# A change to a kernel

A Trainium2 kernel in raw Bass for eight cores. Each change is traced through the code before it is run; then its result is given, and at the end why.

## The inputs

From the reference program:

~~~python
D_MODEL = 1024
BATCH = 8
SEQ = 2048
DEPTH = 1
HEAD_DIM = 64
DIL_CONFIGS = ((128, 1), (512, 4), (2048, 16))
DIL_HEADS = 8
DIL_WIDTH = DIL_HEADS * HEAD_DIM
DIL_BLOCK = 64
NA_HEADS = 8
NA_WIDTH = NA_HEADS * HEAD_DIM
NA_ROWS_MAX = 8
NA_COLS = 16
GRID_W = 64
MEM_LEN = 256
MEM_HEADS = 4
MEM_HEAD_DIM = 128
MEM_WIDTH = MEM_HEADS * MEM_HEAD_DIM
ROPE_THETA = 500000.0
ROPE_DIM = HEAD_DIM // 4
N_BRANCH = 3
BRANCH_WIDTH = 512
EPS = 1e-6
NEG = -1e30
kernel_name = 'hybrid_dilated_neighbourhood_memory_block'
def setup_inputs(seed: int = 0) -> dict:
    key = jax.random.key(seed)
    ks = jax.random.split(key, 14)
    f32 = jnp.float32
    n_in = int(sum(_in_sizes()))
    def nrm(k, shape, scale):
        return jax.random.normal(k, shape, f32) * scale
    return {
        'x': nrm(ks[0], (BATCH, SEQ, D_MODEL), 1.0),
        'mem': nrm(ks[1], (BATCH, MEM_LEN, D_MODEL), 1.0),
        'pre_norm': 1.0 + nrm(ks[2], (DEPTH, D_MODEL), 0.05),
        'w_in': nrm(ks[3], (DEPTH, D_MODEL, n_in), D_MODEL ** -0.5),
        'merge_bias': nrm(ks[4], (DEPTH, N_BRANCH, D_MODEL), 0.1),
        'na_rpb': nrm(ks[5], (DEPTH, NA_HEADS, 2 * NA_ROWS_MAX - 1, 2 * NA_COLS - 1), 0.1),
        'mem_norm': 1.0 + nrm(ks[6], (DEPTH, D_MODEL), 0.05),
        'w_mem_kv': nrm(ks[7], (DEPTH, D_MODEL, 2 * MEM_WIDTH), D_MODEL ** -0.5),
        'w_branch_a': nrm(ks[8], (DEPTH, BRANCH_WIDTH, D_MODEL), BRANCH_WIDTH ** -0.5),
        'w_branch_b': nrm(ks[9], (DEPTH, BRANCH_WIDTH, D_MODEL), BRANCH_WIDTH ** -0.5),
        'w_branch_c': nrm(ks[10], (DEPTH, BRANCH_WIDTH, D_MODEL), BRANCH_WIDTH ** -0.5),
        'w_out': nrm(ks[11], (DEPTH, D_MODEL, D_MODEL), D_MODEL ** -0.5),
        'post_norm': 1.0 + nrm(ks[12], (DEPTH, D_MODEL), 0.05),
    }
~~~

## The kernel

This version passes the check below. Parts that the changes do not touch are left out, as marked.

~~~python
import numpy as np
import ml_dtypes
import concourse.bass as bass
import concourse.mybir as mybir
from concourse.bass_utils import run_bass_kernel_spmd
F32 = mybir.dt.float32
BF16 = mybir.dt.bfloat16
AF = mybir.ActivationFunctionType
ALU = mybir.AluOpType
S = 2048
D = 1024
NIN = 11264
DILS = (1, 4, 16)
OFF_B = 4608
# ... lines 15 to 22 left out
NW = 8
NX = 8
NXO = 6
# ... lines 26 to 31 stand in the diff
DENSE = (4, 5, 6, 7)
MPAIR = ((4, 5), (6, 7), (2, 3), (0, 1))
# ... lines 34 to 61 left out
def band_steps(g):
    dil = DILS[g]
    L = S // dil
    nb = L // 128
# ... lines 66 to 75 left out
    for r in range(dil):
        for j0 in range(0, nb, 2):
            st = []
            for j in (j0, j0 + 1):
# ... lines 80 to 82 left out
                q0 = r * L + lo
# ... lines 84 to 91 left out
class Once:
# ... lines 93 to 95 left out
    def wait_ge(self, sem, value):
        if value > self.passed.get(id(sem), 0):
            self.engine.wait_ge(sem, value)
            self.passed[id(sem)] = value
class Plan:
    def __init__(self):
        self.jobs = []
# ... lines 103 to 109 stand in the diff
        self.idx = {}
        self.issued = 0
        self.free = list(range(NW))
        self.freed = {s: ("dg", 0) for s in range(NW)}
        self.uses = {s: 0 for s in range(NW)}
# ... lines 115 to 121 stand in the diff
        self.qk_ready = {}
        self.qk_free = {}
        self.nd_free = (0, 0)
    def count(self, what, by=1):
        self.n[what] = self.n.get(what, 0) + by
        return self.n[what]
    def now(self, what):
        return self.n.get(what, 0)
    def add(self, kind, **at):
        at["kind"] = kind
        self.jobs.append(at)
        return at
    def turn(self, what, n):
        v = self.ring.get(what, 0)
        self.ring[what] = v + 1
        return v % n
    def later(self, slots, f):
        self.waiting.append([slots, f])
# ... lines 140 to 144 left out
    def bank(self, hold=False):
        while True:
            b = DENSE[self.bank_ring % len(DENSE)]
            self.bank_ring += 1
            if b not in self.held:
                break
        if hold:
            self.held.add(b)
        return b
    def allow(self, limit, after=None):
        self.limit = limit
        self.issue(after)
    def issue(self, after=None):
# ... lines 158 to 164 left out
    def weights(self, name):
        j = self.idx[name]
        assert j < self.issued, (name, j, self.issued)
        return dict(spec=j, slot=self.slot[j], loaded=self.loaded[j])
# ... lines 169 to 173 left out
def build():
    nc = bass.Bass("TRN2", target_bir_lowering=False)
    def din(name, shape, dt=F32):
        return nc.dram_tensor(name, list(shape), dt, kind="ExternalInput").ap()
# ... lines 178 to 184 left out
    g_mem = din("g_mem", [128, D])
# ... lines 186 to 194 left out
    def sb(name, shape, dt):
        return nc.sbuf_tensor(name, list(shape), dt).__enter__()
# ... lines 197 to 206 left out
    twos = sb("twos", [128, 128], BF16)
# ... lines 208 to 212 left out
    pt = sb("pt", [128, NPB, 1024], BF16)
    ps = [pt[:, i, :].rearrange("p (h x) -> p h x", h=2) for i in range(NPB)]
    maskA = sb("maskA", [128, 2, 512], BF16)
# ... lines 216 to 251 stand in the diff
    sqd = [at(32768 + 2048 * i, 2048, BF16) for i in range(2)]
    stat2 = stat[:, :, :].rearrange("p a b -> p (a b)")
    def sem(name):
        return nc.semaphore(name).__enter__()
    c_sem = {k: sem("d_" + k) for k in ("ident", "mb", "gpre", "rope0", "rope1", "gmem", "mask", "gpost")}
    s_set = sem("consts_set")
    s_x = [sem("x_loaded%d" % i) for i in range(NX)]
    s_w = [sem("w_loaded%d" % i) for i in range(NW)]
# ... lines 260 to 266 stand in the diff
        "x_squared", "x_root", "x_rstd", "x_normed", "x_transposed", "hT_by_act", "hT_by_dve"))
    S_ = {k: sem(k) for k in ("dg", "aev", "dev", "pa", "sc", "exp", "mask", "pv", "ae", "de", "arec", "frec", "rm",
                              "rot", "eb", "mg", "mb", "sig", "tt", "uu", "y")}
    s_dg, s_aev, s_dev, s_pa = S_["dg"], S_["aev"], S_["dev"], S_["pa"]
    s_sc, s_exp, s_mask, s_pv = S_["sc"], S_["exp"], S_["mask"], S_["pv"]
    s_ae, s_de, s_arec, s_frec, s_rm, s_rot, s_eb = (S_[k] for k in ("ae", "de", "arec", "frec", "rm", "rot", "eb"))
    s_mg, s_mb, s_sig, s_tt, s_uu, s_y = (S_[k] for k in ("mg", "mb", "sig", "tt", "uu", "y"))
    s_o, s_ss, s_ors, s_ord, s_on, s_fin = (sem(k) for k in (
        "o_done", "o_squared", "o_root", "o_rstd", "o_scaled", "o_final"))
    s_fx = [sem("fx_loaded%d" % i) for i in range(NXO)]
    s_out = [sem("out_stored%d" % i) for i in range(NON)]
    P = Plan()
    def spec(name, ap, nch):
        P.idx[name] = len(P.specs)
        P.specs.append((ap, nch))
    def spec_in(name, c0):
        spec(name, w_in[:, c0:c0 + 256], 8)
    for hf in range(2):
# ... lines 285 to 292 stand in the diff
    spec_in("B0k", OFF_B + 512)
    spec("KM1", w_mem[:, 256:512], 8)
# ... lines 295 to 305 left out
    for nh in range(2):
# ... lines 307 to 311 left out
    for nh in range(2):
        for i in range(2):
            spec("WO%d%d" % (nh, i), w_out[512 * i:512 * i + 512, 512 * nh:512 * nh + 512], 4)
# ... lines 315 to 328 stand in the diff
            if u == 0:
                st["j"] = group_start("v", wname, True, slot=slot, kp=kp, tok=[])
            j = st["j"]
# ... lines 332 to 341 left out
    def v_halves(pi, kp):
        hf, g = pi // 3, AORD[pi // 3][pi % 3]
        dil = DILS[g]
        nbt = S // dil // 128
        st = {}
# ... lines 347 to 353 left out
    def v_group(pi, kp):
        l = v_halves(pi, kp)
        return lambda: (l[0](), l[1]())
    def vB_group(hf, kp):
        st = {}
        l = [v_half("B%dv" % hf, hf, kp, u, (128 * (2 * kp + u), 1), (0, 16), kp == 7, st) for u in range(2)]
        return lambda: (l[0](), l[1]())
    def qk_group(w, which, tb):
        if w < 12:
            hf, g, jj = subs[w]
            wname, dil = "A%d%d%s" % (hf, g, "qk"[which]), DILS[g]
# ... lines 365 to 371 stand in the diff
            P.add("ev", j=j)
            if jj == 1 and tb == 3:
                P.release(wname)
        return f
    rot_of = [None, None]
# ... lines 377 to 385 stand in the diff
        return r
    def rope_chain(w, which, d1=2, d2=3):
# ... lines 388 to 394 left out
    def qk_groups(w, which):
        l = [qk_group(w, which, tb) for tb in range(4)]
        if w < 12:
            l[3] = both(l[3], rope_chain(w, which))
        return l
    def km_chunk(hp):
        def f():
            j = group_start("km", "KM%d" % hp, hp=hp)
            P.add("mm", j=j, u=0, tiles=None)
            group_done(j, aev=True)
            P.n["km%d" % hp] = j["aev"]
            P.n["mem_dg"] = j["dg"]
            P.add("ev", j=j)
            P.release("KM%d" % hp)
        return f
    def vm_chunk(mt):
        def f():
            j = group_start("vm", "VM0", mt=mt, w2=P.weights("VM1"))
            P.add("mm", j=j, u=0, tiles=None)
            group_done(j, aev=True)
            P.n["vm"] = j["aev"]
            P.n["mem_dg"] = j["dg"]
            P.add("ev", j=j)
            if mt == 1:
                P.release("VM0")
                P.release("VM1")
        return f
    def gate_chunk(kind, jp, tb):
        wname = "G%s%d" % (kind, jp // 2)
        def f():
# ... lines 425 to 431 stand in the diff
                j["pa"] = P.n["z_pa%d" % tb] = P.count("pa")
                j["za"] = P.now("za%d" % jp)
                P.gt_free[j["i"]] = (j["dev"], j["pa"])
# ... lines 435 to 443 left out
    def cq_chunk(h, tb):
        wname = "CQ%d" % (h // 2)
# ... lines 446 to 462 left out
    def bias_piece(pair, n):
        k = P.count("eb")
        P.add("bias", pair=pair, w0=NP * (n // 2), w1=(NP, NE)[n // 2], h=n % 2, i=(k - 1) % 2, use=(k + 1) // 2,
              mask=P.now("mask_of%d" % (pair - 2)))
        bias_load()
    def a_final(hf, jj):
# ... lines 469 to 471 left out
        P.later(1, lambda: P.add("arec", j=r))
        def prods():
# ... lines 474 to 481 stand in the diff
            pend_pv.pop(0)()
    def step(**a_):
        j = dict(n=P.count("sc"), ip=P.turn("p", NPB), **a_)
        j["pfree"] = P.p_free[j["ip"]]
        return j
    def att_items(w):
        hf, g, jj = subs[w]
# ... lines 489 to 491 left out
        dil = DILS[g]
        steps, blocks, mi = band_steps(g)
        segs_of = {}
        for si, st in enumerate(steps):
# ... lines 496 to 499 left out
        for bi, lst in segs_of.items():
            for (si, ti) in lst:
                tgt = si
                if bi > 0 and si == max(v_[0] for v_ in segs_of[bi - 1]) and dil == 1:
                    tgt = si + 1
                pv_steps[tgt].append((bi, si, ti))
# ... lines 506 to 514 stand in the diff
                j["mask"] = P.count("mask")
                P.add("mask", j=j)
            return mask
# ... lines 518 to 551 left out
    def run_window(w, dense):
        s_part, pv_part, nslots, n_pv = att_items(w)
        done = 0
        for n in range(nslots):
            drain_pv(1)
            mask = s_part(n)
# ... lines 558 to 570 left out
    vh = [v_halves(0, kp) for kp in range(8)]
    late = []
    def evict_later(f):
        def g():
            n = len(P.jobs)
            f()
# ... lines 577 to 630 stand in the diff
            for n in range(4):
                dense.insert(2 * n + 6, lambda n=n: bias_piece(0, n))
        run_window(w, dense)
# ... lines 634 to 649 stand in the diff
        def prod():
# ... lines 651 to 659 stand in the diff
        items = []
# ... lines 661 to 668 stand in the diff
                    P.add("maskB", j=j)
                def pv():
                    n = P.count("pv")
                    tiles = {t // 2 for (t, _, _, _, _) in st}
                    P.add("pvB", j=j, si=si, last=si == len(steps) - 1, hf=hf, jj=jj, nd=P.nd_free, pv=n,
                          need_v=max(P.v_ready[hf, t] for t in tiles))
# ... lines 675 to 680 left out
    def c_item(h, tb):
        def item():
            i = (4 * h + tb) % 4
            j = step(h=h, i=i, need=max(qc_ready[i], P.now("km%d" % (h // 2))))
            qc_free[i] = j["n"]
# ... lines 686 to 709 stand in the diff
            for n, item in enumerate(items):
                drain_pv(1)
                mask, pv = item()
# ... lines 713 to 716 left out
                goal = (n + 1) * len(dense) // len(items)
                while done < goal:
# ... lines 719 to 725 stand in the diff
                n = 0
                for b in range(3):
                    n = P.count("mg")
                    P.count("mb")
                    if n in (2, 3):
                        drain_pv(3 - n)
                    if n == 8:
                        P.add("wbload")
                    if n == 16:
                        P.add("oload")
# ... lines 736 to 742 stand in the diff
                        P.release("WB%d" % b, "mb")
                    P.tick()
                P.add("msum", nch=4 * nh + nc4, tb=tb, n=n // 3)
    for k in ("pv", "pa", "ae", "de"):
        end[k] = P.now(k)
    wo = [[P.weights("WO%d%d" % (nh, i)) for i in range(2)] for nh in range(2)]
    def tensor_program(nc_):
        pe = Once(nc_.tensor)
        e = nc_.tensor
        def weights(w):
# ... lines 753 to 758 stand in the diff
                pe.wait_ge(s_htd, (t0 + n) // 2)
        for a in P.jobs:
            kind = a["kind"]
            if kind == "xtrans":
                tt = a["tt"]
                pe.wait_ge(c_sem["ident"], 16)
# ... lines 765 to 771 left out
                m.then_inc(s_tr, 1)
# ... lines 773 to 780 stand in the diff
                    tokens_ready(*a["tiles"])
# ... lines 782 to 798 left out
                elif g == "vm":
                    mt = j["mt"]
# ... lines 801 to 812 left out
            elif kind == "score":
                j = a["j"]
                pe.wait_ge(s_hta, 9)
# ... lines 816 to 827 stand in the diff
                pe.wait_ge(s_mask, a["need_m"])
                pe.wait_ge(s_ae, a["nd"][0])
                pe.wait_ge(s_de, a["nd"][1])
                pe.wait_ge(s_set, 2)
                vA, jj = vAs[a["vslot"]], a["jj"]
# ... lines 833 to 838 left out
                m.then_inc(s_pv, 1)
            elif kind == "scoreB":
# ... lines 841 to 853 stand in the diff
                pe.wait_ge(s_aev, a["need_v"])
                pe.wait_ge(s_mask, j["mask"])
                pe.wait_ge(s_ae, a["nd"][0])
                pe.wait_ge(s_de, a["nd"][1])
                st = j["st"]
# ... lines 859 to 865 left out
                m.then_inc(s_pv, 1)
            elif kind == "scoreC":
                j = a["j"]
                pe.wait_ge(s_exp, j["n"] - 1)
                pe.wait_ge(s_aev, j["need"])
                for mt in range(2):
                    m = e.matmul(bank(SB + mt), lhsT=kmT[:, j["h"], mt * 128:(mt + 1) * 128], rhs=qcs[j["i"]],
                                 start=True, stop=True)
# ... lines 874 to 896 stand in the diff
                    pe.wait_ge(s_ae, end["ae"])
                    pe.wait_ge(s_de, end["de"])
# ... lines 899 to 908 left out
                if a["wb"]:
                    wb = weights(a["wb"])
                else:
                    pe.wait_ge(s_wb, 48)
                    wb = wbs[b]
# ... lines 914 to 917 left out
        for tt in range(16):
# ... lines 919 to 932 left out
        b0 = MPAIR[tt % 4][0]
        return psall[:, b0 * 512:(b0 + 2) * 512]
    def scalar_program(nc_):
# ... lines 936 to 939 left out
        for a in P.jobs:
# ... lines 941 to 952 left out
            elif kind == "xtrans" and a["tt"] % 2 == 0:
                tt = a["tt"]
                dst = hT[:, :, tt * 128:(tt + 1) * 128] if tt < 16 else memT[:, :, (tt - 16) * 128:(tt - 15) * 128]
                act.wait_ge(s_tr, tt + 1)
                e.activation(out=dst, in_=bank(SB).bitcast(BF16).rearrange("p (c t) -> p c t", c=8),
                             func=AF.Copy).then_inc(s_hta, 1)
            elif kind == "ev":
# ... lines 960 to 962 left out
                if g == "v":
                    act.wait_ge(s_pv, j["vfree"])
                    e.activation(out=vAs[j["slot"]][:, 2 * j["kp"]:2 * j["kp"] + 2, :],
# ... lines 966 to 974 stand in the diff
                        nm = 512 // dil
                        dst = dst.rearrange("p (r m) -> p r m", r=dil)[:, :, tb * nm:(tb + 1) * nm]
                        o = o.rearrange("p (m r) -> p r m", r=dil)
                    e.activation(out=dst, in_=o, func=AF.Copy).then_inc(s_aev, 1)
                elif g == "km":
                    e.activation(out=kmT[:, 2 * j["hp"]:2 * j["hp"] + 2, :], in_=o.rearrange("p (u n) -> p u n", u=2),
                                 func=AF.Copy).then_inc(s_aev, 1)
                elif g == "vm":
                    e.activation(out=vm[:, j["mt"], :], in_=o, func=AF.Copy).then_inc(s_aev, 1)
                elif g in ("gateA", "gateB", "gateC"):
                    act.wait_ge(s_dev, j["free"][0])
                    act.wait_ge(s_pa, j["free"][1])
                    act.wait_ge(s_rot, 24)
                    e.activation(out=gts[j["i"]], in_=o, func=AF.Tanh, scale=0.5).then_inc(s_aev, 1)
# ... lines 989 to 1001 left out
            elif kind == "acc" and a["j"]["first"]:
                r = a["j"]
                act.wait_ge(s_norm, 18)
                act.wait_ge(s_pv, r["pv"])
                act.wait_ge(s_pa, r["acc_pa"])
                for acc, bk in ((accn, NB), (accd, DB)):
                    av, bv = block_views(acc, bk, r)
                    e.activation(out=av, in_=bv, func=AF.Copy).then_inc(s_ae, 1)
            elif kind == "bias":
                act.wait_ge(s_rp[a["i"]], 16 * a["use"])
                act.wait_ge(s_rot, 24)
                act.wait_ge(s_mask, a["mask"])
# ... lines 1014 to 1016 left out
            elif kind == "fin":
                r = a["j"]
# ... lines 1019 to 1025 stand in the diff
                act.wait_ge(s_mg, n)
                if n > 4:
# ... lines 1028 to 1031 left out
        for tt in range(16):
# ... lines 1033 to 1044 left out
        bi, b0, bw, dil, jj = r["bi"], r["b0"], r["bw"], r["dil"], r["jj"]
# ... lines 1046 to 1051 left out
    def vector_program(nc_):
# ... lines 1053 to 1056 left out
        for a in P.jobs:
# ... lines 1058 to 1101 left out
                dve.wait_ge(c_sem["mask"], 16)
# ... lines 1103 to 1118 left out
            elif kind == "maskB":
                j = a["j"]
                pair = j["pair"]
                dve.wait_ge(s_exp, j["n"])
                dve.wait_ge(s_eb, 4 * pair + 4)
# ... lines 1124 to 1126 left out
                m.then_inc(s_mask, 1)
            elif kind == "fin":
                r = a["j"]
                dve.wait_ge(s_pv, r["pv"])
# ... lines 1131 to 1137 stand in the diff
                dve.wait_ge(s_fden[r["i"]], r["den_n"])
                e.reciprocal(out=c, in_=c).then_inc(s_frec, 1)
            elif kind == "merge":
# ... lines 1141 to 1143 left out
                if n > 4:
                    m_, b_ = (n - 5) // 3, (n - 5) % 3
                    dve.wait_ge(s_uu if b_ < 2 else s_y, m_ + 1)
                e.tensor_tensor(out=tts[(n - 1) % 4], in0=bank(MPAIR[(n - 1) % 4][1]), in1=sgs[(n - 1) % 4],
                                op=ALU.mult).then_inc(s_tt, 1)
        dve.wait_ge(s_mg, 96)
        dve.wait_ge(c_sem["gpost"], 16)
# ... lines 1151 to 1165 left out
        for tt in range(16):
            scale_and_add(tt)
    def pool_program(nc_):
        pool = Once(nc_.gpsimd)
        e = nc_.gpsimd
        for a in P.jobs:
# ... lines 1172 to 1195 left out
            elif kind == "fprod":
                r = a["j"]
                pool.wait_ge(s_fback[r["i"]], r["back_n"])
                pool.wait_ge(s_de, r["de"])
                z = (zb if r["zkind"] == "B" else zc)[:, r["zj"], r["tb"] * 512:(r["tb"] + 1) * 512]
                e.tensor_tensor(out=z, in0=tN[r["i"]], in1=dS[r["i"]], op=ALU.mult).then_inc(s_pa, 1)
            elif kind == "wbload":
                pool.wait_ge(s_mask, end["mask"])
                pool.wait_ge(s_pa, end["pa"])
                pool.wait_ge(s_dev, end["dev"])
# ... lines 1206 to 1208 left out
            elif kind == "msum":
                n, sl = a["n"], slice(a["tb"] * 512, (a["tb"] + 1) * 512)
                pool.wait_ge(s_tt, 3 * n - 1)
# ... lines 1212 to 1222 stand in the diff
        e = nc_.sync
        for a in P.jobs:
            kind = a["kind"]
            if kind == "xload":
                tt, i = a["tt"], a["tt"] % NX
                if tt >= NX:
                    sp.wait_ge(s_norm, tt - NX + 1)
                src = x[tt * 128:(tt + 1) * 128, :] if tt < 16 else mem[(tt - 16) * 128:(tt - 15) * 128, :]
                e.dma_start(out=xss[i], in_=src).then_inc(s_x[i], 16)
# ... lines 1232 to 1254 stand in the diff
                    e.dma_start(out=Rs[o:o + 32, :], in_=src[o + 8:o + 16, :]).then_inc(s_gat[i], 16)
# ... lines 1256 to 1269 stand in the diff
                r = a["j"]
                sp.wait_ge(s_de, r["de"])
# ... lines 1272 to 1282 stand in the diff
                                ).then_inc(s_aback, 16)
            elif kind == "biasload":
                i = a["i"]
                sp.wait_ge(s_rot, 24)
                if a["k"] > 2:
                    sp.wait_ge(s_eb, a["k"] - 2)
                e.dma_start(out=rps[i][:, 0:64 * (a["w1"] - a["w0"])],
                            in_=rpbg[:, a["h"], 64 * a["w0"]:64 * a["w1"]]).then_inc(s_rp[i], 16)
            elif kind == "fden":
                r = a["j"]
                i = r["i"]
                sp.wait_ge(s_ae, r["ae"])
# ... lines 1295 to 1321 left out
                e.dma_start(out=gpost, in_=g_post[:, :]).then_inc(c_sem["gpost"], 16)
# ... lines 1323 to 1325 left out
        for tt in range(3, NXO):
            xo_load(sp, e, tt)
        for tt in range(16):
# ... lines 1329 to 1351 left out
    for g, dil in enumerate(DILS):
# ... lines 1353 to 1362 left out
    mask = np.stack([np.concatenate([band, band], axis=1), np.tile(band[:, 64:192], (1, 4))], axis=1)
# ... lines 1364 to 1411 left out
~~~

## The check

Each version is built for the chip and then run in the instruction-level simulator with its race detector on. The run must end, and the outputs must be finite and agree with the reference within bounds. A version can fail by a data race, a semaphore race, a deadlock, NaN or inf, wrong values, a read of memory that it has not written, or a refusal by the build. The simulator fills memory that was never written with NaN and refuses most reads of bytes that still belong to an earlier tile.

## Change 1, to the kernel above

~~~diff
--- before.py
+++ after.py
@@ -26,6 +26,7 @@
 NON = 3
 NPB = 4
 NFIN = 3
+NGT = 3
 NE = 23
 NP = 12
 SB, NB, DB = 2, 0, 1
@@ -103,7 +104,7 @@
         self.n = {}
         self.bank_ring = 0
         self.held = set()
-        self.emptied = {b: (0, 0) for b in DENSE}
+        self.emptied = {b: (0, 0, 0, 0) for b in DENSE}
         self.ring = {}
         self.waiting = []
         self.specs = []
@@ -115,7 +116,7 @@
         self.slot = {}
         self.loaded = {}
         self.limit = 0
-        self.gt_free = [(0, 0), (0, 0)]
+        self.gt_free = [(0, 0)] * NGT
         self.p_free = [0] * NPB
         self.v_ready = {}
         self.v_free = {}
@@ -216,36 +217,37 @@
     kmT = sb("kmT", [128, 4, 256], BF16)
     vm = sb("vm", [128, 2, 512], BF16)
     psall = nc.psum_tensor("psall", [128, 8 * 512], F32).__enter__()
-    arena = sb("arena", [128, 75264 // 2], BF16)
+    arena = sb("arena", [128, 73216 // 2], BF16)
     def at(off, size, dt):
         v = arena[:, off // 2:(off + size) // 2]
         return v if dt is BF16 else v.bitcast(dt)
     def bank(i):
         return psall[:, i * 512:(i + 1) * 512]
-    QK0 = (16384, 0, 8192)
-    qk = [[at(QK0[i] + 4096 * which, 4096, BF16) for which in range(2)] for i in range(3)]
-    vAs = [at(o, 8192, BF16).rearrange("p (t n) -> p t n", t=16) for o in (32768, 24576)]
-    ropeT = [[at(40960 + 2048 * (2 * g + k), 2048, F32) for k in range(2)] for g in range(3)]
-    rots = [[at(53248 + 1024 * (2 * i + k), 1024, BF16) for k in range(2)] for i in range(2)]
-    rt = [at(57344 + 2048 * k, 2048, F32) for k in range(2)]
-    ebr = [at(o, 5888, BF16).rearrange("p (h w q) -> p h w q", h=2, w=NE) for o in (40960, 52992)]
-    rps = [at(o, 3072, F32) for o in (46848, 49920)]
-    dS = [at(58880 + 4096 * i, 2048, F32) for i in range(NFIN)]
-    tN = [at(60928 + 4096 * i, 2048, F32) for i in range(NFIN)]
-    gts = [at(71168 + 2048 * i, 2048, F32) for i in range(2)]
+    qT = [at(4096 * i, 4096, BF16) for i in range(3)]
+    kT = [at(12288 + 4096 * i, 4096, BF16) for i in range(2)]
+    qk = (qT, kT)
+    vAs = [at(o, 8192, BF16).rearrange("p (t n) -> p t n", t=16) for o in (28672, 20480)]
+    ropeT = [[at(36864 + 2048 * (2 * g + k), 2048, F32) for k in range(2)] for g in range(3)]
+    rots = [[at(49152 + 1024 * (2 * i + k), 1024, BF16) for k in range(2)] for i in range(2)]
+    rt = [at(53248 + 2048 * k, 2048, F32) for k in range(2)]
+    ebr = [at(o, 5888, BF16).rearrange("p (h w q) -> p h w q", h=2, w=NE) for o in (36864, 48896)]
+    rps = [at(o, 3072, F32) for o in (42752, 45824)]
+    dS = [at(54784 + 4096 * i, 2048, F32) for i in range(NFIN)]
+    tN = [at(56832 + 4096 * i, 2048, F32) for i in range(NFIN)]
+    gts = [at(67072 + 2048 * i, 2048, F32) for i in range(NGT)]
     qcs = [memT[:, 2 * i:2 * i + 2, :].rearrange("p c n -> p (c n)") for i in range(4)]
     xss = [a_[:, i // 2, 1024 * (i % 2):1024 * (i % 2) + 1024] for a_ in (accn, accd) for i in range(4)]
     sqs = [za[:, i, :].bitcast(F32) for i in range(4)]
     hbs = [pt[:, i, :] for i in range(4)]
-    gbc, gbm = qk[2][0].bitcast(F32), qk[2][1].bitcast(F32)
+    gbc, gbm = qT[2].bitcast(F32), kT[1].bitcast(F32)
     yT = at(0, 32768, BF16).rearrange("p (c s) -> p c s", c=8)
     sgs = [at(32768 + 2048 * i, 2048, F32) for i in range(4)]
     tts = [at(40960 + 2048 * i, 2048, F32) for i in range(4)]
     uu = at(49152, 2048, F32)
-    wbs = [at(52992 + 4096 * i, 4096, BF16).rearrange("p (c n) -> p c n", c=4) for i in range(3)]
-    gpost = at(65280, 4096, F32)
+    wbs = [at(51200 + 4096 * i, 4096, BF16).rearrange("p (c n) -> p c n", c=4) for i in range(3)]
+    gpost = at(63488, 4096, F32)
     hflat = hT[:, :, :].rearrange("p c s -> p (c s)")
-    xos = [at(69376, 4096, F32), pt[:, 0:2, :].rearrange("p a b -> p (a b)").bitcast(F32),
+    xos = [at(67584, 4096, F32), pt[:, 0:2, :].rearrange("p a b -> p (a b)").bitcast(F32),
            pt[:, 2:4, :].rearrange("p a b -> p (a b)").bitcast(F32)] + [
         hflat[:, 2048 * i:2048 * i + 2048].bitcast(F32) for i in range(3)]
     ons = [hflat[:, 2048 * i:2048 * i + 2048].bitcast(F32) for i in range(3, 6)]
@@ -260,7 +262,7 @@
     s_wb = sem("wb_loaded")
     s_rp = [sem("rp_loaded%d" % i) for i in range(2)]
     s_gat = [sem("rope_gathered%d" % i) for i in range(2)]
-    s_back = [[sem("rope_back%d%d" % (i, k)) for k in range(2)] for i in range(3)]
+    s_back = [[sem("rope_back_%s%d" % ("qk"[k], i)) for i in range(3 - k)] for k in range(2)]
     s_aden, s_ascr, s_aback = sem("a_den"), sem("a_scr"), sem("a_back")
     s_fden, s_fscr, s_fback = ([sem(k + str(i)) for i in range(NFIN)] for k in ("f_den", "f_scr", "f_back"))
     s_sq, s_rs, s_rstd, s_norm, s_tr, s_hta, s_htd = (sem(k) for k in (
@@ -285,8 +287,8 @@
         for g in AORD[hf]:
             for s, sn in ((2, "v"), (0, "q"), (1, "k")):
                 spec_in("A%d%d%s" % (hf, g, sn), 512 * (3 * g + s) + 256 * hf)
+    spec_in("B0v", OFF_B + 1024)
     spec_in("B0q", OFF_B)
-    spec_in("B0v", OFF_B + 1024)
     spec("KM0", w_mem[:, 0:256], 8)
     spec("VM0", w_mem[:, 512:768], 8)
     spec("VM1", w_mem[:, 768:1024], 8)
@@ -315,14 +317,13 @@
     P.allow(1)
     def group_start(kind, wname, hold=False, **a_):
         b = P.bank(hold)
-        fa, fd = P.emptied[b]
-        return dict(g=kind, w=P.weights(wname), bank=b, fa=fa, fd=fd, **a_)
+        return dict(g=kind, w=P.weights(wname), bank=b, emptied=P.emptied[b], **a_)
     def group_done(j, aev=False, dev=False):
         j["dg"] = P.count("dg")
         P.held.discard(j["bank"])
         j["aev"] = P.count("aev") if aev else 0
         j["dev"] = P.count("dev") if dev else 0
-        P.emptied[j["bank"]] = (j["aev"], j["dev"])
+        P.emptied[j["bank"]] = (j["aev"], j["dev"], 0, 0)
     subs = [(hf, g, jj) for hf in range(2) for g in AORD[hf] for jj in range(2)]
     def v_half(wname, slot, kp, u, tok, tiles, last, st):
         def f():
@@ -365,7 +366,8 @@
         else:
             wname, dil, jj = "B%d%s" % ((w - 12) // 2, "qk"[which]), 1, (w - 12) % 2
         def f():
-            j = group_start("qk", wname, jj=jj, which=which, tb=tb, slot=w % 3, dil=dil, free=P.qk_free.get(w % 3, 0))
+            slot = w % (3 - which)
+            j = group_start("qk", wname, jj=jj, which=which, tb=tb, slot=slot, dil=dil, free=P.qk_free.get((which, slot), 0))
             P.add("mm", j=j, u=0, tiles=(4 * tb, 4))
             group_done(j, aev=True)
             P.qk_ready[w, which, tb] = j["aev"]
@@ -377,9 +379,9 @@
     def rope_gather(w, which):
         i = P.turn("rot", 2)
         k = P.count("rot")
-        r = dict(w=w, which=which, slot=w % 3, i=i, k=k, use=(k + 1) // 2, aev=P.qk_ready[w, which, 3],
+        r = dict(w=w, which=which, slot=w % (3 - which), i=i, k=k, use=(k + 1) // 2, aev=P.qk_ready[w, which, 3],
                  g=subs[w][1], back=rot_of[i])
-        r["back_n"] = 32 * P.count("back%d%d" % (r["slot"], which))
+        r["back_n"] = 32 * P.count("back%d%d" % (which, r["slot"]))
         rot_of[i] = r
         P.qk_ready[w, which] = r
         P.add("gather", j=r)
@@ -425,7 +427,7 @@
             j = group_start("gate" + kind, wname, jp=jp, tb=tb)
             P.add("mm", j=j, u=0, tiles=(4 * tb, 4))
             group_done(j, aev=True, dev=True)
-            j["i"] = P.turn("gt", 2)
+            j["i"] = P.turn("gt", NGT)
             j["free"] = P.gt_free[j["i"]]
             P.n["z%s%d_%d" % (kind, jp, tb)] = j["dev"]
             if kind == "A":
@@ -474,8 +476,9 @@
             r["pa"] = P.count("pa", 4)
             P.n["za%d" % (2 * hf + jj)] = r["pa"]
             P.add("aprod", j=r)
-        P.later(2, lambda: P.add("aback", j=r))
-        P.later(4, prods)
+        P.later(2, lambda: P.add("ascr", j=r))
+        P.later(3, lambda: P.add("aback", j=r))
+        P.later(5, prods)
     pend_pv = []
     def drain_pv(keep):
         while len(pend_pv) > keep:
@@ -506,9 +509,9 @@
         ptile = {}
         def s_part(si):
             st = steps[si]
-            j = step(slot=w % 3, w=w, mms=[t[:4] for t in st], back=[P.qk_ready[w, which]["back_n"] for which in range(2)],
+            j = step(w=w, mms=[t[:4] for t in st], back=[P.qk_ready[w, which]["back_n"] for which in range(2)],
                      lo=st[0][3], hi=st[-1][3] + st[-1][2], mi=mi)
-            P.qk_free[w % 3] = j["n"]
+            P.qk_free[0, w % 3] = P.qk_free[1, w % 2] = j["n"]
             ptile[si] = j
             P.add("score", j=j)
             def mask():
@@ -577,54 +580,66 @@
             late.extend(a_ for a_ in P.jobs[n:] if a_["kind"] == "ev")
             P.jobs[n:] = [a_ for a_ in P.jobs[n:] if a_["kind"] != "ev"]
         return g
-    todo = [(t + 2, vh[t // 2][t % 2]) for t in range(16)]
-    todo += [(10 + 2 * tb, qk_group(0, 0, tb)) for tb in range(4)]
+    todo = [(t + 3, vh[t // 2][t % 2]) for t in range(16)]
+    todo += [(it, qk_group(0, 0, tb)) for tb, it in enumerate((10, 11, 14, 18))]
+    todo += [(it, qk_group(0, 1, tb)) for tb, it in enumerate((15, 16, 17, 19))]
     todo.sort(key=lambda e_: e_[0])
-    for tt in range(3):
+    GATE = {3: 0, 9: 1, 13: 2}
+    P.allow(2, after=5)
+    P.allow(3, after=10)
+    def x_load(tt):
+        if tt in GATE:
+            P.add("xgate", w=P.weights(("A00v", "A00q", "A00k")[GATE[tt]]))
         P.add("xload", tt=tt)
-    P.add("xgate", use=1)
-    for tt in range(3, NX):
-        P.add("xload", tt=tt)
+    for tt in range(NX):
+        x_load(tt)
     did = 0
-    AFTER = {6: 2, 11: 3, 14: 4}
     for it in range(20):
-        if it < 18:
+        if it < 16:
             P.add("xnorm", tt=it)
-            if it + NX < 18:
-                P.add("xload", tt=it + NX)
-        if it in AFTER:
-            P.allow(AFTER[it], after=it)
-        if it == 16:
-            P.allow(len(P.specs), after=15)
-        if 1 <= it <= 18:
-            P.add("xtrans", tt=it - 1)
+        if it == 15:
+            P.allow(5, after=15)
+        if it + NX < 18:
+            x_load(it + NX)
+        if 2 <= it < 18:
+            P.add("xtrans", tt=it - 2)
         P.jobs.extend(late)
         late.clear()
         while did < len(todo) and todo[did][0] <= it:
             evict_later(todo[did][1])()
             did += 1
-        if it >= 17:
-            for tb in ((0, 1), (2,), (3,))[it - 17]:
-                evict_later(qk_group(0, 1, tb))()
+            if did == len(todo) - 1:
+                P.jobs.extend(late)
+                late.clear()
+                chain_q = rope_gather(0, 0)
     P.jobs.extend(late)
-    chains = [rope_gather(0, which) for which in range(2)]
-    after = [("rot", 0), ("scatter", 0), ("rot", 1), None, ("scatter", 1)]
-    for n, f_ in enumerate(qk_groups(1, 0) + qk_groups(1, 1)):
+    chain_k = rope_gather(0, 1)
+    P.add("rot", j=chain_q)
+    P.add("scatter", j=chain_q)
+    fill = qk_groups(1, 0) + [v_group(1, kp) for kp in range(4)]
+    with_ = {0: [("xnorm", 16)], 1: [("xnorm", 17)], 2: [("xtrans", 16)], 3: [("xtrans", 17)]}
+    for n, f_ in enumerate(fill):
+        if n == 2:
+            P.add("rot", j=chain_k)
+            P.add("scatter", j=chain_k)
         f_()
-        if n < len(after) and after[n] is not None:
-            P.add(after[n][0], j=chains[after[n][1]])
-        if n >= 5:
+        for kind, tt in with_.get(n, ()):
+            P.add(kind, tt=tt)
+        if n == 4:
+            P.allow(len(P.specs), after=15)
+        if n > 4:
             P.tick()
     for w in range(12):
         vl = []
         if w < 2:
-            vl = [v_group(1, 4 * w + kp) for kp in range(4)]
+            vl = [v_group(1, 4 + kp) for kp in range(4)] if w == 0 else []
         elif w < 10:
             vl = [v_group(w // 2 + 1, 4 * (w % 2) + kp) for kp in range(4)]
         else:
             vl = [vB_group(0, 4 * (w % 2) + kp) for kp in range(4)]
-            vl += [km_chunk(0), vm_chunk(0), vm_chunk(1)] if w == 10 else [km_chunk(1)]
-        dense = qk_groups(w + 2, 0) + vl + qk_groups(w + 2, 1)
+        dense = qk_groups(w + 1, 1) + vl + qk_groups(w + 2, 0)
+        if w >= 10:
+            dense += [km_chunk(0), vm_chunk(0), vm_chunk(1)] if w == 10 else [km_chunk(1)]
         if w == 11:
             dense.insert(1, bias_load)
             dense.insert(2, bias_load)
@@ -634,16 +649,20 @@
     sc_c = float(128 ** -0.5)
     fin_free = [0] * NFIN
     fin_n = {}
-    def fin(zkind, zj, tb, pv):
+    def fin(zkind, zj, tb, pv, banks=(NB, DB)):
         i = P.turn("fin", NFIN)
-        r = dict(zkind=zkind, zj=zj, tb=tb, i=i, free=fin_free[i], pv=pv, ae=P.count("ae"), de=P.count("de"),
+        r = dict(zkind=zkind, zj=zj, tb=tb, banks=banks, i=i, free=fin_free[i], pv=pv, ae=P.count("ae"), de=P.count("de"),
                  z=P.n["z%s%d_%d" % (zkind, zj, tb)], frec=P.count("frec"))
         nd_ = 32 if zkind == "B" else 16
         r["back_before"] = fin_n.get(("back", i), 0)
         r["scr_n"] = fin_n[("scr", i)] = fin_n.get(("scr", i), 0) + 16
         for k in ("den", "back"):
             r[k + "_n"] = fin_n[(k, i)] = fin_n.get((k, i), 0) + nd_
-        P.nd_free = (r["ae"], r["de"])
+        if banks == (NB, DB):
+            P.nd_free = (r["ae"], r["de"])
+        else:
+            P.emptied[banks[0]] = (0, 0, 0, r["de"])
+            P.emptied[banks[1]] = (0, 0, r["ae"], 0)
         assert r["free"] is not None
         fin_free[i] = None
         P.add("fin", j=r)
@@ -651,9 +670,9 @@
             fin_free[i] = P.n["z_pa%d" % tb] = P.count("pa")
             P.add("fprod", j=r)
         P.later(1, lambda: P.add("fden", j=r))
-        P.later(2, lambda: (P.add("frec", j=r), P.add("fscr", j=r)))
-        P.later(3, lambda: P.add("fback", j=r))
-        P.later(4, prod)
+        P.later(3, lambda: (P.add("frec", j=r), P.add("fscr", j=r)))
+        P.later(4, lambda: P.add("fback", j=r))
+        P.later(6, prod)
     def b_items(pair, b):
         hf, jj, w = pair // 2, pair % 2, 12 + pair
         steps = nablocks[b]
@@ -661,8 +680,8 @@
         for si, st in enumerate(steps):
             def item(si=si, st=st):
                 need = max([P.qk_ready[w, 0, b]] + [P.qk_ready[w, 1, t // 4] for (t, _, _, _, _) in st])
-                j = step(slot=w % 3, st=st, b=b, pair=pair, need=need, ncol=st[-1][4] + 64 * st[-1][2])
-                P.qk_free[w % 3] = j["n"]
+                j = step(w=w, st=st, b=b, pair=pair, need=need, ncol=st[-1][4] + 64 * st[-1][2])
+                P.qk_free[0, w % 3] = P.qk_free[1, w % 2] = j["n"]
                 P.add("scoreB", j=j)
                 def mask():
                     j["mask"] = P.n["mask_of%d" % pair] = P.count("mask")
@@ -686,24 +705,29 @@
             P.add("scoreC", j=j)
             def pv():
                 n = P.count("pv")
-                P.add("pvC", j=j, h=h, nd=P.nd_free, pv=n, need_v=P.now("vm"))
+                last = (h, tb) == (3, 3)
+                banks = (NB, DB) if last else (P.bank(), P.bank())
+                emptied = [(0, 0) + P.nd_free] if last else [P.emptied[b] for b in banks]
+                P.add("pvC", j=j, h=h, banks=banks, emptied=emptied, pv=n, need_v=P.now("vm"))
                 P.p_free[j["ip"]] = n
-                fin("C", h, tb, n)
+                fin("C", h, tb, n, banks)
             return None, pv
         return item
     nablocks = na_blocks()
     for pair in range(4):
         w = 12 + pair
-        qkl, vl, gal = [], [], []
+        kl, ql, vl, gal = [], [], [], []
+        if pair < 3:
+            kl = qk_groups(w + 1, 1)
         if pair < 2:
-            qkl = qk_groups(w + 2, 0) + qk_groups(w + 2, 1)
+            ql = qk_groups(w + 2, 0)
             vl = [vB_group(1, 4 * pair + kp) for kp in range(4)]
         else:
             gal = [gate_chunk("A", 2 * (pair - 2) + n // 4, n % 4) for n in range(8)]
         for b in range(4):
             items = b_items(pair, b) + [c_item(pair, b)]
             dense = [cq_chunk(pair, b), gate_chunk("B", pair, b), gate_chunk("C", pair, b)]
-            dense += qkl[2 * b:2 * b + 2] + vl[b:b + 1] + gal[2 * b:2 * b + 2]
+            dense += kl[b:b + 1] + ql[b:b + 1] + vl[b:b + 1] + gal[2 * b:2 * b + 2]
             if pair < 3:
                 dense.insert(2, lambda: bias_piece(pair + 1, b))
             done = 0
@@ -719,7 +743,6 @@
                     dense[done]()
                     done += 1
     end = {k: P.now(k) for k in ("dg", "aev", "dev", "sc", "mask")}
-    emptied = dict(P.emptied)
     for nh in range(2):
         for nc4 in range(4):
             for tb in range(4):
@@ -736,7 +759,8 @@
                     if nh == 0 and nc4 == 0 and tb == 3 and b == 0:
                         assert not P.waiting
                     P.add("merge", nh=nh, nc4=nc4, tb=tb, b=b, n=n, ml=P.weights("ML%d%d%d" % (nh, b, nc4 // 2)),
-                          wb=P.weights("WB%d" % b) if nh == 0 else None, z=P.now("z_pa%d" % tb))
+                          wb=P.weights("WB%d" % b) if nh == 0 else None, z=P.now("z_pa%d" % tb),
+                          emptied=[P.emptied.get(b_, (0, 0, 0, 0)) for b_ in MPAIR[(n - 1) % 4]])
                     if nc4 % 2 == 1 and tb == 3:
                         P.release("ML%d%d%d" % (nh, b, nc4 // 2), "mg")
                     if nh == 0 and nc4 == 3 and tb == 3:
@@ -753,6 +777,9 @@
             pe.wait_ge(s_w[w["slot"]], w["loaded"])
             src, nch = P.specs[w["spec"]]
             return ring[w["slot"]][:, 0:nch * src.shape[1]].rearrange("p (c n) -> p c n", c=nch)
+        def bank_empty(counts):
+            for s_, n in zip((s_aev, s_dev, s_ae, s_de), counts):
+                pe.wait_ge(s_, n)
         def tokens_ready(t0, n):
             pe.wait_ge(s_hta, (t0 + n - 1) // 2 + 1)
             if t0 + n >= 2:
@@ -773,8 +800,7 @@
             elif kind == "mm":
                 j, g = a["j"], a["j"]["g"]
                 if a["u"] == 0:
-                    pe.wait_ge(s_aev, j["fa"])
-                    pe.wait_ge(s_dev, j["fd"])
+                    bank_empty(j["emptied"])
                 wv = weights(j["w"])
                 o = bank(j["bank"])
                 if a["tiles"] is not None:
@@ -816,12 +842,12 @@
                 pe.wait_ge(s_htd, 9)
                 pe.wait_ge(s_exp, j["n"] - 1)
                 for which in range(2):
-                    pe.wait_ge(s_back[j["slot"]][which], j["back"][which])
-                qT, kT = qk[j["slot"]]
+                    pe.wait_ge(s_back[which][j["w"] % (3 - which)], j["back"][which])
+                q_, k_ = qT[j["w"] % 3], kT[j["w"] % 2]
                 for (kt, q0, nq, scol) in j["mms"]:
                     for h in range(2):
-                        m = e.matmul(bank(SB + h)[:, scol:scol + nq], lhsT=kT[h * 64:(h + 1) * 64, kt * 128:kt * 128 + 128],
-                                     rhs=qT[h * 64:(h + 1) * 64, q0:q0 + nq], start=True, stop=True)
+                        m = e.matmul(bank(SB + h)[:, scol:scol + nq], lhsT=k_[h * 64:(h + 1) * 64, kt * 128:kt * 128 + 128],
+                                     rhs=q_[h * 64:(h + 1) * 64, q0:q0 + nq], start=True, stop=True)
                 m.then_inc(s_sc, 1)
             elif kind == "pv":
                 pe.wait_ge(s_aev, a["need_v"])
@@ -841,13 +867,13 @@
                 j = a["j"]
                 pe.wait_ge(s_exp, j["n"] - 1)
                 pe.wait_ge(s_aev, j["need"])
-                qT, kT = qk[j["slot"]]
+                q_, k_ = qT[j["w"] % 3], kT[j["w"] % 2]
                 for (t, u0, n, s0, off) in j["st"]:
                     q0 = 512 * j["b"] + 64 * u0
                     for h in range(2):
                         m = e.matmul(bank(SB + h)[:, off:off + 64 * n],
-                                     lhsT=kT[h * 64:(h + 1) * 64, 128 * t:128 * t + 128],
-                                     rhs=qT[h * 64:(h + 1) * 64, q0:q0 + 64 * n], start=True, stop=True)
+                                     lhsT=k_[h * 64:(h + 1) * 64, 128 * t:128 * t + 128],
+                                     rhs=q_[h * 64:(h + 1) * 64, q0:q0 + 64 * n], start=True, stop=True)
                 m.then_inc(s_sc, 1)
             elif kind == "pvB":
                 j, jj = a["j"], a["jj"]
@@ -874,23 +900,24 @@
                 m.then_inc(s_sc, 1)
             elif kind == "pvC":
                 j = a["j"]
+                nb, db = a["banks"]
                 pe.wait_ge(s_aev, a["need_v"])
                 pe.wait_ge(s_exp, j["n"])
-                pe.wait_ge(s_ae, a["nd"][0])
-                pe.wait_ge(s_de, a["nd"][1])
+                for counts in a["emptied"]:
+                    bank_empty(counts)
                 for mt in range(2):
-                    e.matmul(bank(NB), lhsT=vm[:, mt, a["h"] * 128:(a["h"] + 1) * 128], rhs=ps[j["ip"]][:, mt, :],
+                    e.matmul(bank(nb), lhsT=vm[:, mt, a["h"] * 128:(a["h"] + 1) * 128], rhs=ps[j["ip"]][:, mt, :],
                              start=(mt == 0), stop=(mt == 1))
                 for mt in range(2):
-                    m = e.matmul(bank(DB), lhsT=twos[:, :], rhs=ps[j["ip"]][:, mt, :], start=(mt == 0), stop=(mt == 1))
+                    m = e.matmul(bank(db), lhsT=twos[:, :], rhs=ps[j["ip"]][:, mt, :], start=(mt == 0), stop=(mt == 1))
                 m.then_inc(s_pv, 1)
             elif kind == "merge":
                 tb, b, n = a["tb"], a["b"], a["n"]
                 b0, b1 = MPAIR[(n - 1) % 4]
                 sl = slice(tb * 512, (tb + 1) * 512)
                 if n <= 2:
-                    pe.wait_ge(s_aev, max(emptied[b0][0], emptied[b1][0]))
-                    pe.wait_ge(s_dev, max(emptied[b0][1], emptied[b1][1]))
+                    for counts in a["emptied"]:
+                        bank_empty(counts)
                 elif n == 3:
                     pe.wait_ge(s_exp, end["sc"])
                 elif n == 4:
@@ -966,9 +993,9 @@
                                  in_=o.rearrange("p (u n) -> p u n", u=2), func=AF.Copy).then_inc(s_aev, 1)
                 elif g == "qk":
                     act.wait_ge(s_sc, j["free"])
-                    if j["slot"] == 2:
+                    if j["slot"] == 2 - j["which"]:
                         act.wait_ge(s_norm, 18)
-                    dst, dil, tb = qk[j["slot"]][j["which"]], j["dil"], j["tb"]
+                    dst, dil, tb = qk[j["which"]][j["slot"]], j["dil"], j["tb"]
                     if dil == 1:
                         dst = dst[:, tb * 512:(tb + 1) * 512]
                     else:
@@ -1019,7 +1046,7 @@
                 act.wait_ge(s_pv, r["pv"])
                 act.wait_ge(s_pa, r["free"])
                 act.wait_ge(s_rot, 24)
-                e.activation(out=dS[r["i"]], in_=bank(DB), func=AF.Copy).then_inc(s_ae, 1)
+                e.activation(out=dS[r["i"]], in_=bank(r["banks"][1]), func=AF.Copy).then_inc(s_ae, 1)
             elif kind == "merge":
                 b, n, nch = a["b"], a["n"], 4 * a["nh"] + a["nc4"]
                 act.wait_ge(c_sem["mb"], 16)
@@ -1131,7 +1158,7 @@
                 dve.wait_ge(s_pa, r["free"])
                 dve.wait_ge(s_dev, r["z"])
                 z = (zb if r["zkind"] == "B" else zc)[:, r["zj"], r["tb"] * 512:(r["tb"] + 1) * 512]
-                e.tensor_tensor(out=tN[r["i"]], in0=bank(NB), in1=z, op=ALU.mult).then_inc(s_de, 1)
+                e.tensor_tensor(out=tN[r["i"]], in0=bank(r["banks"][0]), in1=z, op=ALU.mult).then_inc(s_de, 1)
             elif kind == "frec":
                 r = a["j"]
                 c = cB[r["i"]][:, 0:8 if r["zkind"] == "B" else 4]
@@ -1212,11 +1239,12 @@
                 if n > 1:
                     pool.wait_ge(s_y, n - 1)
                 ta, tb_, tc = (tts[(3 * n - 3 + b) % 4] for b in range(3))
+                pool.wait_ge(s_sc, end["sc"])
+                pool.wait_ge(s_pv, end["pv"])
+                pool.wait_ge(s_mask, end["mask"])
                 e.tensor_tensor(out=uu, in0=ta, in1=tb_, op=ALU.add).then_inc(s_uu, 1)
                 pool.wait_ge(s_uu, n)
                 pool.wait_ge(s_tt, 3 * n)
-                pool.wait_ge(s_sc, end["sc"])
-                pool.wait_ge(s_pv, end["pv"])
                 e.tensor_tensor(out=yT[:, a["nch"], sl], in0=uu, in1=tc, op=ALU.add).then_inc(s_y, 1)
     def sync_program(nc_):
         sp = Once(nc_.sync)
@@ -1232,23 +1260,23 @@
                 if tt == 0:
                     e.dma_start(out=ident[:, :], in_=c_ident[:, :]).then_inc(c_sem["ident"], 16)
                     e.dma_start(out=gbc, in_=g_pre[:, :]).then_inc(c_sem["gpre"], 16)
+                if tt == 17:
+                    e.dma_start(out=gbm, in_=g_mem[:, :]).then_inc(c_sem["gmem"], 16)
                 if tt == 15:
-                    e.dma_start(out=gbm, in_=g_mem[:, :]).then_inc(c_sem["gmem"], 16)
-                if tt == 17:
-                    e.dma_start(out=at(40960, 4096, F32).rearrange("p (k n) -> p k n", k=2),
+                    e.dma_start(out=at(36864, 4096, F32).rearrange("p (k n) -> p k n", k=2),
                                 in_=c_rope[:, 0:2, :]).then_inc(c_sem["rope0"], 16)
                     e.dma_start(out=maskA[:, :, :], in_=c_mask[:, :, :]).then_inc(c_sem["mask"], 16)
             elif kind == "xgate":
-                sp.wait_ge(s_w[0], 16 * a["use"])
+                sp.wait_ge(s_w[a["w"]["slot"]], a["w"]["loaded"])
             elif kind == "gather":
                 r = a["j"]
-                src, i = qk[r["slot"]][r["which"]], r["i"]
+                src, i = qk[r["which"]][r["slot"]], r["i"]
                 R, Rs = rots[i]
                 sp.wait_ge(s_aev, r["aev"])
                 if r["back"] is not None:
                     p_ = r["back"]
                     sp.wait_ge(s_rot, p_["k"])
-                    sp.wait_ge(s_back[p_["slot"]][p_["which"]], p_["back_n"])
+                    sp.wait_ge(s_back[p_["which"]][p_["slot"]], p_["back_n"])
                 for h in range(2):
                     o = 64 * h
                     e.dma_start(out=R[o:o + 64, :], in_=src[o:o + 16, :]).then_inc(s_gat[i], 16)
@@ -1256,14 +1284,14 @@
                     e.dma_start(out=Rs[o + 32:o + 64, :], in_=src[o:o + 8, :]).then_inc(s_gat[i], 16)
             elif kind == "scatter":
                 r = a["j"]
-                dst = qk[r["slot"]][r["which"]]
+                dst = qk[r["which"]][r["slot"]]
                 sp.wait_ge(s_rot, r["k"])
                 for h in range(2):
                     o = 64 * h
                     e.dma_start(out=dst[o:o + 16, :], in_=rots[r["i"]][0][o:o + 64, :]).then_inc(
-                        s_back[r["slot"]][r["which"]], 16)
+                        s_back[r["which"]][r["slot"]], 16)
                 if r["k"] == 4:
-                    e.dma_start(out=at(45056, 8192, F32).rearrange("p (k n) -> p k n", k=4),
+                    e.dma_start(out=at(40960, 8192, F32).rearrange("p (k n) -> p k n", k=4),
                                 in_=c_rope[:, 2:6, :]).then_inc(c_sem["rope1"], 16)
                     e.dma_start(out=mb_sb[:, :], in_=mbias[:, :]).then_inc(c_sem["mb"], 16)
             elif kind == "aden":
@@ -1272,11 +1300,13 @@
                 sp.wait_ge(s_ascr, 16 * (r["k"] - 1))
                 for h in range(2):
                     e.dma_start(out=cA[64 * h:64 * h + 64, :], in_=accd[64 * h:64 * h + 1, r["jj"], :]).then_inc(s_aden, 16)
-            elif kind == "aback":
+            elif kind == "ascr":
                 r = a["j"]
                 sp.wait_ge(s_arec, r["k"])
                 sp.wait_ge(s_aback, 32 * (r["k"] - 1))
                 e.dma_start(out=scr_a[:, :].rearrange("h (p c) -> (h p) c", p=64), in_=cA[:, :]).then_inc(s_ascr, 16)
+            elif kind == "aback":
+                r = a["j"]
                 sp.wait_ge(s_ascr, 16 * r["k"])
                 for h in range(2):
                     e.dma_start(out=accd[64 * h:64 * h + 64, r["jj"], :], in_=scr_a[h:h + 1, :].broadcast_to((64, S))
~~~

### Trace

1. Hunks in diff order:
   - `NGT = 3`, and `gt_free` gets three entries.
   - `P.emptied` becomes four counts (aev, dev, ae, de).
   - The arena shrinks to 73216 bytes, with `qT` x3, `kT` x2 and everything from `vAs` on moved.
   - `s_back` is indexed by which, then slot.
   - `B0v` is ordered before `B0q`.
   - `group_start`/`group_done` carry the 4-tuple, and the q/k slots become `w % (3 - which)`.
   - In `a_final`, `ascr` is split from `aback` and the delays become 2, 3, 5.
   - The prologue is reordered: `todo`, `GATE`, `fill`, late mem tiles.
   - `fin` gains `banks`, with delays 1, 3, 4, 6 in place of 1, 2, 3, 4.
   - `pvC` uses dense banks except for the last.
   - The merge reads `P.emptied` per instruction.
   - Pool waits move ahead of `uu`, plus `s_mask`.
   - Sync: `gbm` loads at tt 17, rope0 at tt 15, and `xgate` waits on a named weight.

2. Arena in bytes. `qT` is 0..12288, `kT` ..20480, `vAs[1]` 20480..28672, `vAs[0]` 28672..36864. `ropeT` is 36864..49152, `rots` ..53248, `rt` ..57344. `dS`/`tN` run 54784..67072 and `gts` 67072..73216. The end equals the arena size exactly. `rt` overlaps `dS[0]` and the first 512 bytes of `tN[0]`, the same relative overlap as before, since all of these moved by 4096. ACT's write of `dS` is closed by `act.wait_ge(s_rot, 24)`.

3. Is a q or k slot overwritten while still read? For `kT`, w=2 reuses slot 0 of w=0. Window w runs `qk_groups(w + 1, 1)` and `qk_groups(w + 2, 0)`, so k of w=2 is written in window 1, after the last score of w=0. `P.qk_free[0, w % 3] = P.qk_free[1, w % 2] = j["n"]` supplies the `s_sc` wait. `gbc` in `qT[2]` and `gbm` in `kT[1]` are covered by `if j["slot"] == 2 - j["which"]: act.wait_ge(s_norm, 18)`, true for q slot 2 and k slot 1. This holds.

4. Prologue gates. `P.allow(3, after=10)` runs before `x_load`, so `P.weights` passes its assertion for all three specs. SP's gate before tt 9 needs the second weight, released after load 5; the gate before tt 13 needs the third, after load 10. Loads 5 and 10 precede those gates on SP. No cycle appears. The issuing body is left out.

5. `pvC` in dense banks. Are the two banks distinct and drained? `P.bank()` advances the ring each call and skips `held`. The next user of the numerator bank waits `s_de` and of the denominator bank `s_ae`, through `bank_empty`. The last pvC, (3,3), uses NB/DB with `[(0, 0) + P.nd_free]`. Merge 1 takes banks 4 and 5, and its list is read when it is added, so earlier C fins are included.

6. Merge buffers. `sgs[2]`, `sgs[3]` (36864..40960) lie over `ebr[0]`, last read by masks of pair 2. PE waited on pair 3's mask counts in `pvB` before merge 3, and ACT waits `s_mg`, so this is ordered. `tts[3]` touches `ebr[1]` at 48896..49152; the chain mask, PE `pvB`, `s_mg`, ACT, `s_sig` reaches DVE. `uu` (49152..51200) lies over `ebr[1]`; the moved `pool.wait_ge(s_mask, end["mask"])` stands before its first write.

7. Does `assert r["free"] is not None` still hold at delay 6 with three slots? Each block of b makes two fins, so the slot of a B fin is reused by the C fin of the next block. With 8 query rows and about 34 to 36 row-tile pairs of 64 columns, a block takes about five B items plus one C. If each item ticks once (the tick line there is left out), seven ticks separate the two fins. Six are needed, so the assertion appears to hold.

8. Now the end of the fin chain. The item loop calls `drain_pv(1)` before each item, so after the last item two pvs are pending: the last B and C(3,3). The merge loop does `if n in (2, 3): drain_pv(3 - n)`. C(3,3) is therefore drained at n=3, and its `fin` registers `P.later(6, prod)`. `P.tick()` stands at the indentation of the `for b` body, so there is one tick per n.

9. Counting from 6: after n=3, 5 remain; n=4, 4; n=5, 3; n=6, 2; n=7, 1; n=8, 0. `prod` adds `fprod` at the tick that ends n=8. The body of `tick` is left out; this takes a delay of k to mean k ticks, and firing one tick later would only move it to n=9. Before the change, delay 4 fired at the end of n=6.

10. What stands between? `if n == 8: P.add("wbload")` comes at the start of n=8, before that tick. So in `P.jobs` `wbload` now precedes the last `fprod`; formerly it followed it. Does the assertion catch it? `assert not P.waiting` runs at nh 0, nc4 0, tb 3, b 0, which is n=10, when the list is already empty. The build goes through it.

11. Pool runs `for a in P.jobs` in order. Its `wbload` branch has `pool.wait_ge(s_pa, end["pa"])`, and `end["pa"]` is `P.now("pa")` taken after all merges. That count includes the `P.count("pa")` made in the last `prod`. The matching increment is `e.tensor_tensor(out=z, ...).then_inc(s_pa, 1)` in Pool's own `fprod`, now later in Pool's stream. Can another engine supply it? Every numbered `pa` count has its own producer, so the total falls one short until that `fprod` runs. Pool waits for itself.

12. The stall spreads. `msum` 3 and later lie behind `wbload` on Pool, so `s_uu` and `s_y` stop. DVE's `dve.wait_ge(s_uu if b_ < 2 else s_y, m_ + 1)` then blocks, followed by ACT and PE. The outputs are never stored. No schedule avoids this, since it is program order on one engine.

13. Remaining places. The last chain's `fden`, `fscr` and `fback` jobs come at the ticks of n=3, 5 and 6 and depend on nothing behind `wbload`. The `a_final` split keeps `s_aback` before `scr_a` is rewritten and `s_ascr` before it is read.

14. Weighing: addresses, slots and bank waits close in the printed lines. The longer fin delay puts the last product behind a Pool wait that counts it. The forecast is a deadlock, certain on every schedule, with the unseen `tick` body as the only reservation.

Verdict before the run: it deadlocks (chance of passing: 5 in 100).

### Result

The version deadlocked.

~~~text
DeadlockException: Deadlock detected!
simulate(): machine quiescent with 5 timeline(s) still parked — deadlock:
  Core 0: PL waits for an instruction of its own.
  Core 0: PL is stuck at I-10757 (EventSemaphore, just before kernel.py:1234): pa (Sem157) is 63 and must be >= 64. PL I-10763 (TensorTensor, kernel.py:1228) would add 1, but comes 6 instructions after this wait, on the same engine.
  Core 0: SP is stuck at I-11584 (EventSemaphore, just before kernel.py:1352): pa (Sem157) is 63 and must be >= 64. PL I-10763 (TensorTensor, kernel.py:1228) would add 1, but comes 6 instructions after I-10757, where PL is stuck.
  Core 0: DVE is stuck at I-10045 (EventSemaphore, just before kernel.py:1174): mb (Sem170) is 9 and must be >= 10. PE I-5787 (Matmult, kernel.py:942) would add 1, but comes 4 instructions after I-5783, where PE is stuck; 86 more instructions would add to it.
  Core 0: ACT is stuck at I-8631 (EventSemaphore, just before kernel.py:1056): mg (Sem169) is 10 and must be >= 11. PE I-5796 (Matmult, kernel.py:930) would add 1, but comes 13 instructions after I-5783, where PE is stuck; 85 more instructions would add to it.
  Core 0: PE is stuck at I-5783 (EventSemaphore, just before kernel.py:942): pa (Sem157) is 63 and must be >= 64. PL I-10763 (TensorTensor, kernel.py:1228) would add 1, but comes 6 instructions after I-10757, where PL is stuck.
~~~

## Trying a fix

Steps 9 to 11 found this fault. PL's stuck wait is `pool.wait_ge(s_pa, end["pa"])` of `wbload`, 63 against 64, and the later TensorTensor is the last `fprod`. `wbload` must follow that product. At n=10 `assert not P.waiting` proves it does, so the longer delays can stay.

~~~diff
--- before.py
+++ after.py
@@ -753,5 +753,5 @@
                     if n in (2, 3):
                         drain_pv(3 - n)
-                    if n == 8:
+                    if n == 10:
                         P.add("wbload")
                     if n == 16:
~~~

At n=10 every delayed job is already in the list, so Pool issues its last product before it waits for 64. `msum` 1 to 3 then precede `wbload`, and none of them uses the weights it loads. PE first needs `wbs` at n=49, and `oload` at n=16 already follows the product. No space or count changes. The remaining risk is a race in the final merge or output part that the deadlock hid, since several buffers moved there. Chance of passing: 85 in 100.

The patched version passed the check.

The run confirms that no Pool wait stands before an increment it counts, and it showed no race in the final part (the patched version was not run on a chip). The patch cures the fault: the order in `P.jobs` changes, while every wait and the delays of change 1 stay. The `wbs` load now also follows `msum` 3. The printed lines show no second place to mend.

## Why change 1 failed

The rule comes from the code: Pool takes `P.jobs` in order, so a Pool wait cannot be met by a Pool instruction behind it. Before the change, the delay of 4 put the last `fprod` ahead of `wbload`, and nothing else in the printed lines kept them in that order.

A chip would hang too (not run): the order is within one queue, which the Trainium skill's PSUM page calls strict FIFO, and its hang page lists unsatisfiable waits as a cause.

The trace in hindsight. Steps 8 to 11 decided it, and their counts hold. The message settles step 9's reservation about the unseen `tick` body as far as the verdict needs: the producer lies behind the wait, whether the tick is that of n=8 or of n=9.

Step 12 is false in "DVE's `dve.wait_ge(s_uu if b_ < 2 else s_y, m_ + 1)` then blocks, followed by ACT and PE". PE waits on pa itself. DVE waits for an mb count and ACT for an mg count, both of which PE gives. At n=10 DVE's quoted wait asks only `s_y` 2, and `msum` 2 lies before `wbload` in the failing version.

Step 7 rested on an estimated item count and a left-out tick line; the build did get through that assertion. Step 8's append of the pending pv is also left out.

Two details are wrong without bearing on the verdict. Step 1's "everything from `vAs` on moved" is too broad, since `yT`, `sgs`, `tts` and `uu` keep their addresses. Step 6 calls the `s_mask` wait in `msum` moved, but the diff adds it; only the `s_sc` and `s_pv` waits move.

To carry over. When a deferred job's delay is lengthened, recount where it lands in the job list against the jobs on the same engine whose wait counts its increment, here `fprod` against `wbload` with `end["pa"]`.
